# A change to a kernel

A Trainium2 kernel in Tile. Each change is traced through the code before it is run; then its result is given, and at the end why.

## The inputs

From the reference program:

~~~python
D_MODEL = 1024
BATCH = 1
SEQ = 128
DEPTH = 2
DEC_BATCH = 1
DEC_SEQ = 512
PAST_LEN = 128
GRID_W = 64
HEAD_DIM = 64
N_EVEN = (DEPTH + 1) // 2
N_ODD = DEPTH // 2
H_A = 8
Q_RANK = 256
KV_RANK = 128
NOPE_A = 64
ROPE_A = 32
V_A = 64
QK_A = NOPE_A + ROPE_A
H_B = 8
NA_ROWS = 8
NA_COLS = 16
H_C = 8
KV_C = 2
H_D = 8
KV_D = 2
SWA_HALF = 128
QBLOCK = 128
ROPE_THETA = 10000.0
EPS = 1e-6
NEG_INF = -1e30
EVEN_SPLITS = (Q_RANK, KV_RANK, ROPE_A, H_A * V_A, H_B * HEAD_DIM, H_B * HEAD_DIM, H_B * HEAD_DIM, H_B * HEAD_DIM)
EVEN_IN = sum(EVEN_SPLITS)
EVEN_MIX = H_A * V_A + H_B * HEAD_DIM
ODD_SPLITS = (H_C * HEAD_DIM, KV_C * HEAD_DIM, KV_C * HEAD_DIM, H_C * HEAD_DIM, H_D * HEAD_DIM, KV_D * HEAD_DIM, KV_D * HEAD_DIM, H_D * HEAD_DIM)
ODD_IN = sum(ODD_SPLITS)
ODD_MIX = H_C * HEAD_DIM + H_D * HEAD_DIM
kernel_name = 'hybrid_diffusion_prefix_trunk_step'
~~~

The reference program's inputs, by name, type and shape:

~~~text
x_prompt: float32 [1, 128, 1024]
x_sample: float32 [1, 512, 1024]
cache_mla_ckv: float32 [1, 1, 128, 128]
cache_mla_krope: float32 [1, 1, 128, 32]
cache_na_k: float32 [1, 1, 8, 128, 64]
cache_na_v: float32 [1, 1, 8, 128, 64]
cache_gqa_k: float32 [1, 1, 2, 128, 64]
cache_gqa_v: float32 [1, 1, 2, 128, 64]
cache_swa_k: float32 [1, 1, 2, 128, 64]
cache_swa_v: float32 [1, 1, 2, 128, 64]
c: float32 [1, 1024]
c_ctx: float32 [1024]
norm_g: float32 [2, 1024]
w_mod: float32 [2, 1024, 3072]
b_mod: float32 [2, 3072]
w_in_even: float32 [1, 1024, 2976]
mla_qa_g: float32 [1, 256]
w_q_up: float32 [1, 256, 768]
mla_kva_g: float32 [1, 128]
w_kv_up: float32 [1, 128, 1024]
mla_q_g: float32 [1, 96]
mla_k_g: float32 [1, 96]
na_q_g: float32 [1, 64]
na_k_g: float32 [1, 64]
na_rpb: float32 [1, 8, 15, 31]
w_out_even: float32 [1, 1024, 1024]
w_in_odd: float32 [1, 1024, 2560]
gqa_q_g: float32 [1, 64]
gqa_k_g: float32 [1, 64]
swa_q_g: float32 [1, 64]
swa_k_g: float32 [1, 64]
swa_sink: float32 [1, 8]
w_out_odd: float32 [1, 1024, 1024]
~~~

## The kernel

This version passes the check below. Parts that the changes do not touch are left out, as marked.

~~~python
from contextlib import ExitStack
import numpy as np
import concourse.bass as bass
import concourse.tile as tile
from concourse import mybir
from concourse._compat import with_exitstack
F32 = mybir.dt.float32
F32R = mybir.dt.float32r
AF = mybir.ActivationFunctionType
OP = mybir.AluOpType
AX = mybir.AxisListType
PSUM = bass.MemoryType.PSUM
DRAM = bass.MemoryType.DRAM
D = 1024
EPS = 1e-6
BIG = 1e30
BB = (2900, 2950, 2600, 2950)
EFILL = 3750
BUDA = 1040
CF0, CF1 = 6000, 3250
BUDC0, BUDC1 = 2000, 1900
BUDD0, BUDD = 950, 1100
NGD = 2
NW, NRAW = 9, 4
C_G, C_B, C_NAQ, C_NAK, C_MQ, C_MK, N_COLS = 0, 16, 64, 65, 66, 67, 68
R_QA, R_KVA, R_NAK, R_MQ, R_MK = 0, 256, 384, 512, 576
R_GQ, R_GK, R_SQ, R_SK, R_SINK, N_ROWS = 640, 768, 896, 1024, 1152, 1160
@with_exitstack
def trunk_kernel(ctx: ExitStack, tc: tile.TileContext, a: dict):
    nc = tc.nc
    V, S, G, T = nc.vector, nc.scalar, nc.gpsimd, nc.tensor
    dma = nc.sync.dma_start
    def pool(name, side="left", bufs=1, space=None):
        kw = dict(name=name, bufs=bufs, reuse_waits="tile")
        if space is not None:
            kw["space"] = space
        else:
            kw["side"] = side
        return tc.alloc_tile_pool(**kw)
    psum = pool("psum", space=PSUM)
    def ps_s():
        return psum.tile([128, 2, 512], F32, tag="S", name="ps_s", bufs=2)
    def ps_t():
        return psum.tile([128, 512], F32, tag="T", name="ps_t", bufs=4)
    def f32(ap):
        return ap.bitcast(F32)
    const = pool("const")
    wp = pool("wp")
    ident = const.tile([128, 128], F32, name="ident")
    cols = const.tile([128, N_COLS], F32, name="cols")
    cT = const.tile([128, 8, 2], F32, name="cT")
    sc = const.tile([128, 8, 32], F32, name="sc")
    bs1 = const.tile([128, 16], F32, name="bs1")
    modS = const.tile([128, 2, 8, 2], F32, name="modS")
    modB = const.tile([128, 2, 8, 2], F32, name="modB")
    modG = const.tile([128, 2, 8, 2], F32, name="modG")
    gcol = const.tile([128, 4], F32, name="gcol")
    S.preload_act_table_set("natural_log_exp_and_others")
    dma(out=cT, in_=a["cT"])
    dma(out=cols, in_=a["cols"])
    dma(out=ident, in_=a["ident"])
    V.memset(sc, 0.0)
    ce = const.tile([128, 8, 2], F32, name="ce")
# ... lines 64 to 74 left out
    epsc = const.tile([128, 1], F32, name="epsc")
    V.memset(epsc, EPS)
    def rstd(p, ss, n, d, nm, bias=None):
        w = p.tile([128, n], F32, tag="rw" + nm, name="rw", bufs=2)
        y = p.tile([128, n], F32, tag="ry" + nm, name="ry", bufs=2)
        t = p.tile([128, n], F32, tag="rt" + nm, name="rt", bufs=2)
        S.activation(out=y, in_=ss, func=AF.Ln, scale=1.0 / d, bias=epsc if bias is None else bias)
        if bias is None:
            V.tensor_scalar(out=w, in0=ss, scalar1=-0.5 / d, scalar2=-0.5 * EPS, op0=OP.mult, op1=OP.add)
        else:
            V.tensor_scalar(out=w, in0=ss, scalar1=1.0 / d, scalar2=bias, op0=OP.mult, op1=OP.add)
            V.tensor_scalar(out=w, in0=w, scalar1=-0.5, scalar2=None, op0=OP.mult)
        hold["act"] = S.activation(out=y, in_=y, func=AF.Exp, scale=-0.5).ins
        if n == 1:
            V.scalar_tensor_tensor(out=t, in0=y, scalar=y, in1=w, op0=OP.mult, op1=OP.mult)
        else:
            V.tensor_tensor(out=t, in0=y, in1=y, op=OP.mult)
            V.tensor_tensor(out=t, in0=t, in1=w, op=OP.mult)
        V.scalar_tensor_tensor(out=y, in0=t, scalar=1.5, in1=y, op0=OP.add, op1=OP.mult)
        return y
    def seg(src, off, n, nseg=1, stride=0):
        X = src.shape[1]
        def f(k):
            return bass.AP(tensor=src.tensor, offset=src.offset + k * 128 * X + off,
                           ap=[[X, 128], [stride, nseg], [1, n]])
        return f
    we, wo = a["w_in_even"], a["w_in_odd"]
# ... lines 102 to 114 left out
    EARLY = (range(4, 8), range(4))
    LATE = (range(4), range(4, 8))
    def wo_pieces(l):
        return [("WO%d%d" % (l, hf), k) for ks in (EARLY[l], LATE[l]) for hf in range(2) for k in ks]
    pieces = [(c, k) for c in ("BP0", "BP1", "BP2", "BP3", "E0", "GA") for k in range(8)] + wo_pieces(0)
    pieces += [(c, k) for c in ("C1", "GC", "C2", "D1", "GD") for k in range(8)] + wo_pieces(1)
    raws, W = {}, {}
    st = {"load": 0, "conv": 0}
    def load_raw():
        i = st["load"]
        if i >= len(pieces):
            return
        st["load"] += 1
        c, k = pieces[i]
        f, ns, n = chunks[c]
        if i < 8:
            t = sp.tile([128, 512], F32, tag="raw0", name="raw0", bufs=8)
        else:
            t = wp.tile([128, 512], F32, tag="raw", name="raw", bufs=NRAW)
        hold["raw"] = dma(out=t[:, 0:ns * n].rearrange("p (s n) -> p s n", s=ns), in_=f(k)).ins
        raws[i] = t
    hold = {}
    def split_w(dst_hi, dst_lo, src, i):
        S.activation(out=dst_hi, in_=src, func=AF.Copy)
        (V if i % 2 else G).tensor_tensor(out=dst_lo, in0=src, in1=f32(dst_hi), op=OP.subtract)
    def after(key, f):
        with tc.issue_after(hold[key]):
            f()
    wextra = []
    def wtile():
        if wextra:
            p, nm, left = wextra[0]
            wextra[0] = (p, nm, left - 1)
            if left == 1:
                wextra.pop(0)
            return p.tile([128, 2, 512], F32R, name="%s%d" % (nm, left))
        return wp.tile([128, 2, 512], F32R, tag="W", name="W", bufs=NW)
    def conv(odd=None):
        i = st["conv"]
        if i >= len(pieces):
            return
        st["conv"] += 1
        c, k = pieces[i]
        _, ns, n = chunks[c]
        w = ns * n
        t = wtile()
        r = raws.pop(i)
        split_w(t[:, 0, 0:w], t[:, 1, 0:w], r[:, 0:w], i if odd is None else odd)
        W[c, k] = t
        if i >= 8:
            load_raw()
    PASS = ((0, 0), (0, 1), (1, 0))
    def wmod_load(p, l, c0s, n, bufs):
        t = p.tile([128, 8, len(c0s) * n], F32, tag="wm", name="wm", bufs=bufs)
        src = a["w_mod"]
        for i, c0 in enumerate(c0s):
            hold["wm"] = dma(out=t[:, :, i * n:(i + 1) * n],
                in_=bass.AP(tensor=src.tensor, offset=src.offset + l * D * 3 * D + c0,
                            ap=[[3 * D, 128], [128 * 3 * D, 8], [1, n]])).ins
        return t
    def matvec(wm, n, out, ps):
        for r in range(2):
            for g in range(4):
                T.matmul(ps[32 * g:32 * g + 32, 0:n], lhsT=sc[:, 4 * r + g, :], rhs=wm[:, 4 * r + g, 0:n],
                         start=(r == 0), stop=(r == 1))
        S.activation(out=out, in_=ps[:, 0:n], func=AF.Copy)
    def mod_cols(p, ms, ps):
        for u in range(2):
            T.transpose(ps[:, 128 * u:128 * u + 128], ms[:, 128 * u:128 * u + 128], ident)
        mc = p.tile([128, 2, 2], F32, tag="mc", name="mc", bufs=2)
        V.tensor_reduce(out=mc, in_=ps[:, 0:256].rearrange("p (u g v) -> p u v g", u=2, g=4)[:, :, 0:2], axis=AX.X, op=OP.add)
        return mc
    def mod_T(l, j, p, ms, ps):
        mc = mod_cols(p, ms, ps)
        V.tensor_scalar(out=modS[:, l, j, :], in0=mc[:, 0], scalar1=bs1[:, 8 * l + j:8 * l + j + 1],
                        scalar2=cols[:, C_G + 8 * l + j:C_G + 8 * l + j + 1], op0=OP.add, op1=OP.mult)
        V.tensor_scalar(out=modB[:, l, j, :], in0=mc[:, 1], scalar1=cols[:, C_B + 24 * l + j:C_B + 24 * l + j + 1],
                        scalar2=None, op0=OP.add)
    def mod_G(l, i, p, ms, ps):
        mc = mod_cols(p, ms, ps)
        for u in range(2):
            j = 2 * i + u
            V.tensor_scalar(out=modG[:, l, j, :], in0=mc[:, u],
                            scalar1=cols[:, C_B + 24 * l + 16 + j:C_B + 24 * l + 17 + j], scalar2=None, op0=OP.add)
    def gate_rows(l, p, which):
        gb = p.tile([128, 1024], F32, name="gb%d" % which)
        for h in range(2):
            ps = ps_t()
            for i in range(4):
                T.transpose(ps[:, 128 * i:128 * i + 128], modG[:, l, 4 * h + i, which:which + 1].to_broadcast([128, 128]),
                            ident)
            copy_ps(gb[:, 512 * h:512 * h + 512], ps)
        return gb
    def xrow(x, t, perm):
        if t == 4:
            return a["x_prompt"]
        src = a["x_sample"]
        if perm:
            return bass.AP(tensor=src.tensor, offset=src.offset + 16 * t * D, ap=[[D, 16], [64 * D, 8], [1, D]])
        return src[128 * t:128 * t + 128, :]
    def norm_rows(p, x):
        j = p.tile([128, 1024], F32, tag="junk", name="junk", bufs=1)
        ss = p.tile([128, 1], F32, tag="nss", name="nss", bufs=2)
        S.activation(out=j, in_=x, func=AF.Square, accum_out=ss)
        r = rstd(p, ss, 1, D, "n")
        V.tensor_scalar(out=x, in0=x, scalar1=r, scalar2=None, op0=OP.mult)
    def h_evac(hT, l, j, n0, n, ps, p, v, mix=False):
        sc_, sh_ = modS[:, l, j, v:v + 1], modB[:, l, j, v:v + 1]
        hi, lo = hT[:, j, 0, n0:n0 + n], hT[:, j, 1, n0:n0 + n]
        hold["h"] = S.activation(out=hi, in_=ps, func=AF.Identity, scale=sc_, bias=sh_).ins
        t = p.tile([128, n], F32, tag="h32_%d" % n, name="h32", bufs=2)
        if mix and j % 2:
            S.activation(out=t, in_=ps, func=AF.Identity, scale=sc_, bias=sh_)
        else:
            V.tensor_scalar(out=t, in0=ps, scalar1=sc_, scalar2=sh_, op0=OP.mult, op1=OP.add)
        (V if mix and j % 2 or l == 0 and j == 7 else G).tensor_tensor(out=lo, in0=t, in1=f32(hi), op=OP.subtract)
    def tok_units(hT, t, c, c0, c1, post, last):
        box = {}
        def unit(k0):
            def f():
                if k0 == 0:
                    box["ps"] = ps_t()
                ps = box["ps"]
                for k in (k0, k0 + 1):
                    for i, (x, y) in enumerate(PASS):
                        T.matmul(ps[:, 0:c1 - c0], lhsT=hT[:, k, x, 128 * t:128 * t + 128],
                                 rhs=W[c, k][:, y, c0:c1], start=(k == 0 and i == 0), stop=(k == 7 and i == 2))
                if last:
                    conv()
                    conv()
                if k0 == 6:
                    post(t, ps)
            return f
        return [(6 * (c1 - c0) / 2.4, unit(k)) for k in (0, 2, 4, 6)]
    def gate_units(hT, c, c0, dst, p, last, bufs=2):
        box = {}
        def unit(hf, k0):
            def f():
                if hf == 0 and k0 == 0:
                    box["g"] = dst()
                if k0 == 0:
                    box["ps"] = ps_t()
                ps, g = box["ps"], box["g"]
                for k in (k0, k0 + 1):
                    for i, (x, y) in enumerate(PASS):
                        T.matmul(ps[:, 0:320], lhsT=W[c, k][:, x, c0:c0 + 128],
                                 rhs=hT[:, k, y, 320 * hf:320 * hf + 320],
                                 start=(k == 0 and i == 0), stop=(k == 7 and i == 2))
                if last and hf == 1:
                    conv()
                    conv()
                if k0 == 6:
                    gs = g[:, 320 * hf:320 * hf + 320]
                    e = p.tile([128, 320], F32, tag="ge", name="ge", bufs=bufs)
                    S.activation(out=e, in_=ps[:, 0:320], func=AF.Exp, scale=-1.0)
                    S.activation(out=e, in_=e, func=AF.Ln, bias=1.0)
                    S.activation(out=e, in_=e, func=AF.Exp, scale=-1.0)
                    V.tensor_tensor(out=gs, in0=ps[:, 0:320], in1=e, op=OP.mult)
            return f
        return [(6 * 320 / 2.4, unit(hf, k)) for hf in range(2) for k in (0, 2, 4, 6)]
    filler = []
    credit = [0.0]
    def fill(ns):
        credit[0] += ns
        while filler and credit[0] > 0:
            c, f = filler.pop(0)
            f()
            credit[0] -= c
    def drain():
        fill(1e9)
        credit[0] = 0.0
    def emit(units):
        for _, f in units:
            f()
    evn = [0]
    def copy_ps(out, in_):
        evn[0] += 1
        if evn[0] % 2:
            V.tensor_copy(out, in_)
        else:
            S.activation(out=out, in_=in_, func=AF.Copy)
    def softmax_fin(P, den, n, w):
        V.reciprocal(out=den, in_=den)
        G.tensor_tensor(out=P, in0=P, in1=den[:, :, None].to_broadcast([128, n, w]), op=OP.mult)
    def gate_mul(y, o, g, perm):
        if perm:
            V.tensor_tensor(out=y.rearrange("p (r c) -> p c r", r=8), in0=o.rearrange("p (c r) -> p c r", r=8),
                            in1=g.rearrange("p (c r) -> p c r", r=8), op=OP.mult)
        else:
            V.tensor_tensor(out=y, in0=o, in1=g, op=OP.mult)
    BANDS = ((0, 3, 0, 768), (0, 4, 3, 256), (2, 6, 8, 384), (3, 6, 12, 0))
    def band_pair(p, Q, KH, KL, Vt, nb, sink, y, g, perm, budget, mid=None, late=False, pre=None):
        Ps, PT = {}, {}
        rden = p.tile([128, 4, 128], F32, tag="rden", name="rden", bufs=1) if late else None
        for e in range(2):
            PT[e] = p.tile([128, 15, 128], F32, tag="PT", name="PT", bufs=2)
        def scores(j):
# ... lines 312 to 318 left out
            for e in range(2):
                T.matmul(s[:, e, 0:w], lhsT=Q[e][:, qs], rhs=KH[e][:, 128 * b0:128 * b1], start=True, stop=False)
            for e in range(2):
                T.matmul(s[:, e, 0:w], lhsT=Q[e][:, qs], rhs=KL[e][:, 128 * b0:128 * b1], start=False, stop=True)
            P = p.tile([128, 2, 512], F32, tag="P", name="P", bufs=3)
            m = p.tile([128, 2], F32, tag="m", name="m", bufs=4)
            den = p.tile([128, 2], F32, tag="den", name="den", bufs=4)
# ... lines 326 to 341 left out
            if sink is not None:
                es = p.tile([128, 2], F32, tag="es", name="es", bufs=4)
# ... lines 344 to 359 left out
        def transp(j):
            P, w = Ps.pop(j)
            if j == 4:
# ... lines 363 to 365 left out
                pt = p.tile([128, 256], F32, tag="PTp", name="PTp", bufs=1)
# ... lines 367 to 374 left out
        def prompt_out(pt):
            ps = ps_t()
            for e in range(2):
                T.matmul(ps[64 * e:64 * e + 64, 0:128], lhsT=Vt("p", e), rhs=pt[:, 128 * e:128 * e + 128],
                         start=True, stop=True)
            V.tensor_tensor(out=y(512, 640), in0=ps[:, 0:128], in1=g[:, 512:640], op=OP.mult)
        def norm_gate():
            ps = ps_t()
            for j in range(4):
                T.transpose(ps[:, 128 * j:128 * j + 128], rden[:, j], ident)
            V.tensor_tensor(out=g[:, 0:512], in0=ps, in1=g[:, 0:512], op=OP.mult)
        def out():
            o = ps_t()
            parts = (("c", 0, 2, 0), ("c", 11, 2, 256), (0, 1, 2, 0), (1, 2, 3, 0), (2, 6, 3, 128), (3, 10, 2, 256))
            for i, (kc, i0, nj, q0) in enumerate(parts):
                for e in range(2):
                    T.matmul(o[64 * e:64 * e + 64, q0:q0 + 128 * nj], lhsT=Vt(kc, e),
                             rhs=PT[e][:, i0:i0 + 3 * (nj - 1) + 1:3, :], start=(i == 0), stop=(i == len(parts) - 1),
                             skip_group_check=True)
            gate_mul(y(0, 512), o, g[:, 0:512], perm)
        scores(4)
# ... lines 396 to 419 left out
    class Full:
        def __init__(self, p, npair, prep, score, Vt, y, gates, g0, perm, budget, tail=None):
            self.__dict__.update(locals())
            self.P, self.PT, self.Pp = {}, {}, {}
        def gate(self, i):
            return self.gates[self.g0 + i]
        def s_step(self, h, t):
# ... lines 427 to 429 left out
            P = p.tile([128, 640], F32, tag="P", name="P", bufs=4)
            m = p.tile([128, 1], F32, tag="m", name="m", bufs=4)
            den = p.tile([128, 1], F32, tag="den", name="den", bufs=4)
# ... lines 433 to 438 left out
        def p_step(self, i):
# ... lines 440 to 443 left out
            P = p.tile([128, 2, 128], F32, tag="Pp", name="Pp", bufs=1)
            m = p.tile([128, 2], F32, tag="mp", name="mp", bufs=2)
            den = p.tile([128, 2], F32, tag="denp", name="denp", bufs=2)
# ... lines 447 to 452 left out
        def t_step(self, h, t):
            p = self.p
            if t == 0:
                self.PT[h] = p.tile([128, 5, 512], F32, tag="PT", name="PT", bufs=2)
            PT = self.PT[h]
            P = self.P[h, t]
# ... lines 459 to 467 left out
        def pt_step(self, i):
            p = self.p
            P = self.Pp.pop(i)
# ... lines 471 to 473 left out
            pt = p.tile([128, 256], F32, tag="PTp", name="PTp", bufs=1)
            copy_ps(pt, ps[:, 0:256])
            ps = ps_t()
            for e in range(2):
                T.matmul(ps[64 * e:64 * e + 64, 0:128], lhsT=self.Vt(4, 2 * i + e), rhs=pt[:, 128 * e:128 * e + 128],
                         start=True, stop=True)
            V.tensor_tensor(out=self.y[i][:, 512:640], in0=ps[:, 0:128], in1=self.gate(i)[:, 512:640], op=OP.mult)
        def out(self, i):
            o = ps_t()
            for kc in range(5):
                for e in range(2):
                    T.matmul(o[64 * e:64 * e + 64, :], lhsT=self.Vt(kc if kc < 4 else 5, 2 * i + e),
                             rhs=self.PT[2 * i + e][:, kc, :], start=(kc == 0), stop=(kc == 4))
            gate_mul(self.y[i][:, 0:512], o, self.gate(i)[:, 0:512], self.perm)
        def run(self):
# ... lines 489 to 491 left out
            LAG = 2
# ... lines 493 to 515 left out
    def hi_lo(p, hi, lo, src, gain=None):
        if gain is None:
            S.activation(out=hi, in_=src, func=AF.Copy)
            V.tensor_tensor(out=lo, in0=src, in1=f32(hi), op=OP.subtract)
        else:
            S.activation(out=hi, in_=src, func=AF.Copy, scale=gain)
            V.scalar_tensor_tensor(out=lo, in0=src, scalar=gain, in1=f32(hi), op0=OP.mult, op1=OP.subtract)
    def acopy(out, in_, gain=None):
        if gain is None:
            S.activation(out=out, in_=in_, func=AF.Copy)
        else:
            S.activation(out=out, in_=in_, func=AF.Copy, scale=gain)
    def lo_of(out, src, hi, gain=None):
        if gain is None:
            V.tensor_tensor(out=out, in0=src, in1=f32(hi), op=OP.subtract)
        else:
            V.scalar_tensor_tensor(out=out, in0=src, scalar=gain, in1=f32(hi), op0=OP.mult, op1=OP.subtract)
    def q_stack(Q, e, ps, c0, c1, gain):
        a0, a1 = 64 * e, 64 * e + 64
        b0, b1 = 64 - 64 * e, 128 - 64 * e
        gn = None if gain is None else gain[a0:a1]
        acopy(Q[a0:a1, c0:c1], ps[a0:a1], gn)
        lo_of(Q[b0:b1, c0:c1], ps[a0:a1], Q[a0:a1, c0:c1], gn)
    def k_dup(K, e, dst, src, gain=None):
        a0, a1 = 64 * e, 64 * e + 64
        gn = None if gain is None else gain[a0:a1]
        for h0 in (0, 64):
            acopy(dst(K[h0:h0 + 64]), src[a0:a1], gn)
    def transposes(ps, srcs):
        for i, s in enumerate(srcs):
            w = s.shape[1]
            T.transpose(ps[0:w, 128 * i:128 * i + 128], s, ident)
# ... lines 548 to 550 left out
    hT = hp.tile([128, 8, 2, 640], F32R, name="hT")
    yAt = y0.tile([128, 4, 640], F32, name="yAt")
    yBt = yBp.tile([128, 4, 640], F32, name="yBt")
    upraw = yAt.rearrange("p a n -> p (a n)")
    yA = [yAt[:, i, :] for i in range(4)]
    yB = [yBt[:, i, :] for i in range(4)]
    gA = []
    gB = []
    def new_gB():
        gB.append(bp.tile([128, 640], F32, tag="gB", name="gB", bufs=2))
        return gB[-1]
    def new_gA():
        gA.append(ga.tile([128, 640], F32, tag="gA", name="gA", bufs=4))
        return gA[-1]
    sp = pool("start")
    wms = {}
    def start_load(q):
        wms[q] = wmod_load(sp, 0, (1024 + 256 * q, 256 * q), 256, 3)
    xs = []
    for t in range(5):
        x = sp.tile([128, 1024], F32, name="x%d" % t)
        dma(out=x, in_=xrow(None, t, True))
        xs.append(x)
    for q in range(4):
        start_load(q)
        load_raw()
        load_raw()
    for _ in range(NRAW):
        load_raw()
    for t in range(5):
        norm_rows(sp, xs[t])
    def start_mod(q):
        ps, pc = ps_t(), ps_t()
        ms = sp.tile([128, 512], F32, tag="ms", name="ms", bufs=2)
        matvec(wms.pop(q), 512, ms, ps)
        for u in range(4):
            T.transpose(pc[:, 128 * u:128 * u + 128], ms[:, 128 * u:128 * u + 128], ident)
        mc = sp.tile([128, 4, 2], F32, tag="mc", name="mc", bufs=2)
        V.tensor_reduce(out=mc, in_=pc.rearrange("p (u g v) -> p u v g", u=4, g=4)[:, :, 0:2], axis=AX.X, op=OP.add)
        for i in range(2):
            j = 2 * q + i
            V.tensor_scalar(out=modS[:, 0, j, :], in0=mc[:, i], scalar1=bs1[:, j:j + 1],
                            scalar2=cols[:, C_G + j:C_G + j + 1], op0=OP.add, op1=OP.mult)
            V.tensor_scalar(out=modB[:, 0, j, :], in0=mc[:, 2 + i], scalar1=cols[:, C_B + j:C_B + j + 1],
                            scalar2=None, op0=OP.add)
    def start_h(j):
        pa, pb = ps_t(), ps_t()
        for t in range(4):
            T.transpose(pa[:, 128 * t:128 * t + 128], xs[t][:, 128 * j:128 * j + 128], ident)
        T.transpose(pb[:, 0:128], xs[4][:, 128 * j:128 * j + 128], ident)
        h_evac(hT, 0, j, 0, 512, pa, sp, 0)
        h_evac(hT, 0, j, 512, 128, pb[:, 0:128], sp, 1)
    acc = [ps_s(), ps_s(), ps_t()]
    accs = [acc[0][:, 0], acc[0][:, 1], acc[1][:, 0], acc[1][:, 1], acc[2]]
    def start_proj(j):
        for i, (x, y) in enumerate(PASS):
            for t in range(5):
                T.matmul(accs[t][:, 0:384], lhsT=hT[:, j, x, 128 * t:128 * t + 128], rhs=W["BP0", j][:, y, 0:384],
                         start=(j == 0 and i == 0), stop=(j == 7 and i == 2), skip_group_check=True)
    def start_proj_last():
        for t in range(5):
            for i, (x, y) in enumerate(PASS):
                T.matmul(accs[t][:, 0:384], lhsT=hT[:, 7, x, 128 * t:128 * t + 128], rhs=W["BP0", 7][:, y, 0:384],
                         start=False, stop=(i == 2), skip_group_check=True)
    for j in range(8):
        if j % 2 == 0:
            start_mod(j // 2)
        start_h(j)
        conv()
        if j > 0:
            start_proj(j - 1)
    start_proj_last()
    for _ in range(NW - 8):
        conv()
    sp.release()
    e0p = pool("e0p", side="right")
    bp = pool("bp")
    naK = bp.tile([128, 4, 128], F32, name="naK")
    naV = bp.tile([128, 512], F32, name="naV")
    maskB = bp.tile([128, 896], F32, name="maskB")
    nakrow = bp.tile([128, 128], F32, name="nakrow")
    rows = a["rows"]
    KLB = [bp.tile([128, 896], F32R, name="KLB%d" % e) for e in range(2)]
    for e in range(2):
        G.memset(f32(KLB[e])[64 - 64 * e:128 - 64 * e, :], 0.0)
    def brow(t, r0, n):
        dma(out=t, in_=bass.AP(tensor=rows.tensor, offset=rows.offset + r0, ap=[[0, 128], [1, n]]))
    dma(out=naK, in_=a["nakT"])
    dma(out=naV, in_=a["nav"])
    dma(out=maskB, in_=a["maskB"])
    brow(nakrow, R_NAK, 128)
    qk, vv = {}, {}
    def b_new(p):
        qk[p] = bp.tile([128, 5, 256], F32, tag="qk", name="qk", bufs=1)
        vv[p] = bp.tile([128, 5, 128], F32, tag="vv", name="vv", bufs=2)
    def b_cache(p):
        kn = bp.tile([128, 128], F32, tag="kn", name="kn", bufs=1)
        G.tensor_tensor(out=kn, in0=qk[p][:, 4, 128:256], in1=nakrow, op=OP.mult)
        dma(out=a["new_na_k"][2 * p:2 * p + 2].rearrange("h t d -> t h d"),
            in_=kn.rearrange("t (h d) -> t h d", h=2))
        dma(out=a["new_na_v"][2 * p:2 * p + 2].rearrange("h t d -> t h d"),
            in_=vv[p][:, 4, :].rearrange("t (h d) -> t h d", h=2))
    def b_post(p):
        def f(t, ps):
            S.activation(out=vv[p][:, t, :], in_=ps[:, 256:384], func=AF.Copy)
            q = qk[p][:, t, :]
            V.tensor_copy(q, ps[:, 0:256])
            sq = bp.tile([128, 256], F32, tag="sq", name="sq", bufs=2)
            S.activation(out=sq, in_=q, func=AF.Square)
            ss = bp.tile([128, 4], F32, tag="ss", name="ss", bufs=2)
            V.tensor_reduce(out=ss, in_=sq.rearrange("p (h d) -> p h d", h=4), axis=AX.X, op=OP.add)
            r = rstd(bp, ss, 4, 64, "b")
            qv = q.rearrange("p (h d) -> p h d", h=4)
            G.tensor_tensor(out=qv, in0=qv, in1=r[:, :, None].to_broadcast([128, 4, 64]), op=OP.mult)
            if t == 4:
                b_cache(p)
        return f
    def b_prep(p):
        gq, gk = gcol[:, 0:1], gcol[:, 1:2]
        Q, KH = [], []
        for e in range(2):
            Q.append(bp.tile([128, 640], F32R, tag="Q", name="Q", bufs=2))
            KH.append(bp.tile([128, 896], F32R, tag="KH", name="KH", bufs=2))
# ... lines 674 to 693 left out
    def b_bias(p):
        nb = []
        for e in range(2):
            r = bp.tile([128, 384], F32, tag="rpb", name="rpb", bufs=2)
            dma(out=r, in_=a["rpbT"][2 * p + e])
            t = bp.tile([128, 1152], F32, tag="nb", name="nb", bufs=2)
# ... lines 700 to 703 left out
            G.tensor_tensor(out=t[:, 896:1152], in0=maskB[:, 640:896], in1=r[:, 128:384], op=OP.subtract)
            nb.append(t)
        return nb
    erow = e0p.tile([128, 384], F32, name="erow")
    kr = e0p.tile([128, 6, 32], F32, name="kr")
    lats = {}
    def e0_post(t, ps):
        j = bp.tile([128, 256], F32, tag="sq", name="sq", bufs=2)
        ss = e0p.tile([128, 2], F32, tag="ess2", name="ess2", bufs=2)
        S.activation(out=j, in_=ps[:, 0:256], func=AF.Square, scale=1.0 / 16, accum_out=ss[:, 0:1])
        S.activation(out=j[:, 0:128], in_=ps[:, 256:384], func=AF.Square, scale=128 ** -0.5, accum_out=ss[:, 1:2])
        S.activation(out=kr[:, t, :], in_=ps[:, 384:416], func=AF.Copy)
        r = rstd(e0p, ss, 2, 1, "l")
        l = e0p.tile([128, 384], F32, tag="lat", name="lat", bufs=5)
        V.scalar_tensor_tensor(out=l[:, 0:256], in0=ps[:, 0:256], scalar=r[:, 0:1], in1=erow[:, 0:256],
                               op0=OP.mult, op1=OP.mult)
        V.scalar_tensor_tensor(out=l[:, 256:384], in0=ps[:, 256:384], scalar=r[:, 1:2], in1=erow[:, 256:384],
                               op0=OP.mult, op1=OP.mult)
        if t == 4:
            dma(out=a["new_mla_ckv"], in_=l[:, 256:384])
            dma(out=a["new_mla_krope"], in_=kr[:, 4, :])
        lats[t] = l
    with tc.issue_after(hold["raw"]):
        brow(erow, R_QA, 384)
        dma(out=kr[:, 5, :], in_=a["krope_c"])
        dma(out=upraw[:, 0:1024], in_=a["w_kv_up"])
        for k in range(2):
            dma(out=upraw[:, 1024 + 768 * k:1792 + 768 * k], in_=a["w_q_up"][128 * k:128 * k + 128, :])
    b_new(0)
    sq0 = bp.tile([128, 5, 256], F32, tag="PT", name="sq0", bufs=2)
    ss0 = bp.tile([128, 20], F32, name="ss0")
# ... lines 735 to 739 left out
    r0 = rstd(bp, ss0, 20, 64, "b0")
    hold0 = hold["act"]
    for z, t0, n in groups:
        holdn = V.tensor_tensor(out=qk[0][:, t0:t0 + n].rearrange("p t (h d) -> p t h d", d=64),
                        in0=z[:, :, 0:256].rearrange("p t (h d) -> p t h d", d=64),
                        in1=r0[:, 4 * t0:4 * (t0 + n)].rearrange("p (t h) -> p t h", h=4)[:, :, :, None].to_broadcast([128, n, 4, 64]),
                        op=OP.mult).ins
    for z, t0, n in groups:
        S.activation(out=vv[0][:, t0:t0 + n], in_=z[:, :, 256:384], func=AF.Copy)
    b_cache(0)
    for p in range(4):
        if p == 0:
            u = gate_units(hT, "BP%d" % p, 384, new_gB, bp, True)
            with tc.issue_after(holdn):
                emit(u[:-4])
            with tc.issue_after(hold0), tc.issue_after(holdn):
                emit(u[-4:])
        nb = b_bias(p)
        prep = b_prep(p)
        if p > 0:
            emit(gate_units(hT, "BP%d" % p, 384, new_gB, bp, True))
        if p < 3:
            b_new(p + 1)
# ... lines 763 to 767 left out
        def Vt(kc, e, p=p):
            if kc == "c":
                return naV[:, 128 * p + 64 * e:128 * p + 64 * e + 64]
            return vv[p][:, 4 if kc == "p" else kc, 64 * e:64 * e + 64]
        band_pair(bp, *prep, Vt, nb, None, lambda c0, c1, p=p: yB[p][:, c0:c1], gB[p], True, BB[p])
        drain()
    bp.release()
    ga = pool("ga")
    at = pool("at")
    Aq = at.tile([128, 5, 8, 96], F32, name="Aq")
    Ak = at.tile([128, 6, 8, 96], F32, name="Ak")
    Av = at.tile([128, 6, 8, 64], F32, name="Av")
    ep = pool("ep")
    wq = ep.tile([128, 2, 2, 768], F32R, name="wq")
    wkv = ep.tile([128, 2, 1024], F32R, name="wkv")
    ropeE = ep.tile([128, 2, 5, 32], F32, name="ropeE")
    tabs = ep.tile([128, 4, 5, 32], F32, name="tabs")
    krow = ep.tile([128, 128], F32, name="krow")
    ckT = ep.tile([128, 128], F32, name="ckT")
    ck2 = ep.tile([128, 2, 128], F32R, name="ck2")
    dma(out=ropeE, in_=a["ropeE"])
    brow(krow, R_MQ, 128)
    dma(out=ckT, in_=a["ckvT"])
    for i in range(4):
        base, r0 = ropeE[:, i % 2], (i // 2) * 64 + (i % 2) * 32
        G.tensor_tensor(out=tabs[:, i], in0=base, in1=krow[:, None, r0:r0 + 32].to_broadcast([128, 5, 32]), op=OP.mult)
    split_w(wkv[:, 0, :], wkv[:, 1, :], upraw[:, 0:1024], 0)
    for k in range(2):
        split_w(wq[:, k, 0, :], wq[:, k, 1, :], upraw[:, 1024 + 768 * k:1792 + 768 * k], 1)
    hi_lo(ep, ck2[:, 0, :], ck2[:, 1, :], ckT)
    krs = ep.tile([128, 6], F32, name="krs")
    def e_rope_k(t):
        j = ep.tile([128, 32], F32, tag="kj", name="kj", bufs=2)
        S.activation(out=j, in_=kr[:, t, :], func=AF.Square, accum_out=krs[:, t:t + 1])
        V.tensor_scalar(out=krs[:, t:t + 1], in0=krs[:, t:t + 1], scalar1=1.0 / 96, scalar2=EPS, op0=OP.mult, op1=OP.add)
        rot = ep.tile([128, 32], F32, tag="rot", name="rot", bufs=2)
        tt = min(t, 4)
        V.tensor_tensor(out=rot, in0=kr[:, t, :], in1=tabs[:, 2, tt, :], op=OP.mult)
        if t < 4:
            m2 = ep.tile([128, 32], F32, tag="m2", name="m2", bufs=2)
            V.tensor_tensor(out=m2[:, 0:16], in0=kr[:, t, 16:32], in1=tabs[:, 3, tt, 0:16], op=OP.mult)
            V.tensor_tensor(out=m2[:, 16:32], in0=kr[:, t, 0:16], in1=tabs[:, 3, tt, 16:32], op=OP.mult)
            V.tensor_tensor(out=rot, in0=rot, in1=m2, op=OP.add)
        return rot
    def e_kv(t, lhs):
        ps = ps_s()
        for u in range(2):
            for i, (x, y) in enumerate(PASS):
                hold["mm"] = T.matmul(ps[:, u, :], lhsT=lhs(x), rhs=wkv[:, y, 512 * u:512 * u + 512], start=(i == 0),
                                      stop=(i == 2)).ins
        rot = e_rope_k(t)
        pv = ps.rearrange("p u (h x) -> p (u h) x", x=128)
        V.tensor_copy(Ak[:, t, :, 0:64], pv[:, :, 0:64])
        S.activation(out=Av[:, t], in_=pv[:, :, 64:128], func=AF.Copy)
        sq = ep.tile([128, 8, 96], F32, tag="esq", name="esq", bufs=1)
        S.activation(out=sq[:, :, 0:64], in_=pv[:, :, 0:64], func=AF.Square)
        ss = ep.tile([128, 8], F32, tag="ess", name="ess", bufs=2)
# ... lines 825 to 830 left out
    def e_q(t, LT):
# ... lines 832 to 839 left out
        sq = ep.tile([128, 8, 96], F32, tag="esq", name="esq", bufs=1)
# ... lines 841 to 843 left out
        ss = ep.tile([128, 8], F32, tag="ess", name="ess", bufs=2)
# ... lines 845 to 852 left out
        m1 = ep.tile([128, 8, 32], F32, tag="qm1", name="qm1", bufs=1)
        m2 = ep.tile([128, 8, 32], F32, tag="qm2", name="qm2", bufs=1)
# ... lines 855 to 859 left out
    def e_up(t):
        l = lats.pop(t)
        ps = ps_t()
        transposes(ps, [l[:, 128 * i:128 * i + 128] for i in range(3)])
        LT = ep.tile([128, 2, 384], F32R, tag="LT", name="LT", bufs=1)
        hi_lo(ep, LT[:, 0, :], LT[:, 1, :], ps[:, 0:384])
        e_q(t, LT)
        e_kv(t, lambda x: LT[:, x, 256:384])
# ... lines 868 to 874 left out
    tail = gate_units(hT, "GA", 384, new_gA, ep, False, 1)
    after("mm", lambda: emit(tail))
    after("act", lambda: [conv() for _ in range(8)])
    ep.release()
    e0p.release()
    hp.release()
    ap = pool("ap")
    partd = pool("partd", space=DRAM)
    parts = [partd.tile([640, 1024], F32, name="part%d" % l) for l in range(2)]
    def split_y(p, yt, src, t, i):
        r = S.activation(out=yt[:, :, 0, :], in_=src[:, :, 128 * t:128 * t + 128], func=AF.Copy).ins
        (V if i % 2 else G).tensor_tensor(out=yt[:, :, 1, :], in0=src[:, :, 128 * t:128 * t + 128],
                                          in1=f32(yt[:, :, 0, :]), op=OP.subtract)
        return r
    def part_units(l, src, p):
        out = []
        for t in range(5):
            for hf in range(2):
                box = {}
                def unit(u, t=t, hf=hf, box=box):
                    def f():
                        if u == 0:
                            if hf == 0:
                                yts[t] = p.tile([128, 4, 2, 128], F32R, tag="ytp", name="ytp", bufs=2)
                                split_y(p, yts[t], src, t, t)
                            box["ps"] = ps_t()
                        ps = box["ps"]
                        for i in (2 * u, 2 * u + 1):
                            k = EARLY[l][i]
                            for j, (x, y) in enumerate(PASS):
                                T.matmul(ps, lhsT=yts[t][:, i, x, :], rhs=W["WO%d%d" % (l, hf), k][:, y, :],
                                         start=(i == 0 and j == 0), stop=(i == 3 and j == 2))
                            if t == 4:
                                conv()
                        if u == 1:
                            c = p.tile([128, 512], F32, tag="part", name="part", bufs=2)
                            copy_ps(c, ps)
                            dma(out=parts[l][128 * t:128 * t + 128, 512 * hf:512 * hf + 512], in_=c)
# ... lines 913 to 916 left out
    def mod_units(p, l, what):
        out = []
        for i in range(4 if what == "gate" else 8):
            box = {}
            def ld(i=i, box=box):
                if what == "gate":
                    box["wm"] = wmod_load(p, l, (2048 + 256 * i,), 256, 2)
                else:
                    box["wm"] = wmod_load(p, l, (1024 + 128 * i, 128 * i), 128, 2)
            def mv(i=i, box=box):
                box["ms"] = p.tile([128, 256], F32, tag="ms", name="ms", bufs=2)
                matvec(box["wm"], 256, box["ms"], ps_t())
            def tr(i=i, box=box):
                (mod_G if what == "gate" else mod_T)(l, i, p, box["ms"], ps_t())
            out.append((ld, mv, tr))
        return out
    mods = mod_units(ap, 0, "gate") + mod_units(ap, 1, "ss") + mod_units(ap, 1, "gate")
    mods[0][0]()
    mods[1][0]()
    for i, (ld, mv, tr) in enumerate(mods):
        def f(i=i, mv=mv):
            mv()
            if i + 2 < len(mods):
                mods[i + 2][0]()
        filler += [(1000, f), (250, tr)]
    AK = {}
    gmq, gmk = gcol[:, 2:3], gcol[:, 3:4]
    def a_prep(h):
        H = ap.tile([96, 11 * 128], F32R, tag="AH", name="AH", bufs=2)
        L = ap.tile([96, 11 * 128], F32R, tag="AL", name="AL", bufs=2)
        p1, p2 = ps_t(), ps_t()
        transposes(p1, [Ak[:, t, h, :] for t in range(4)])
        hi_lo(ap, H[:, 0:512], L[:, 0:512], p1[0:96], gmk[0:96])
        transposes(p2, [Aq[:, t, h, :] for t in range(4)])
        hi_lo(ap, H[:, 768:1280], L[:, 768:1280], p2[0:96], gmq[0:96])
        p3 = ps_t()
        transposes(p3, [Ak[:, 5, h, :], Ak[:, 4, h, :], Aq[:, 4, h, :]])
        hi_lo(ap, H[:, 512:768], L[:, 512:768], p3[0:96, 0:256], gmk[0:96])
        hi_lo(ap, H[:, 1280:1408], L[:, 1280:1408], p3[0:96, 256:384], gmq[0:96])
        AK[h] = (H, L)
    def a_score(h, t, s):
        t_ = AK[h]
        if t == 4:
            for i, (x, y) in enumerate(PASS):
                T.matmul(s, lhsT=t_[x][:, 1280:1408], rhs=t_[y][:, 640:768], start=(i == 0), stop=(i == 2))
            return
        for i, (x, y) in enumerate(PASS):
            for u in range(2):
                T.matmul(s[:, u, 0:320], lhsT=t_[x][:, 768 + 128 * t:896 + 128 * t], rhs=t_[y][:, 320 * u:320 * u + 320],
                         start=(i == 0), stop=(i == 2))
# ... lines 967 to 974 left out
    def out_proj(l, src, p, xin, start, half, done):
        ysp, xres, pres, gbs = {}, {}, {}, []
        def split(t):
            ysp[t] = p.tile([128, 4, 2, 128], F32R, tag="yt", name="yt", bufs=2 if l else 3)
            split_y(p, ysp[t], src, t, t + 1)
        def load(t):
            q = ldp if l or t % 2 == 0 else p
            x = q.tile([128, 1024], F32, tag="xres", name="xres", bufs=5 if l else 1)
            dma(out=x, in_=xin(t))
            xres[t] = x
            x = q.tile([128, 1024], F32, tag="pres", name="pres", bufs=5 if l else 1)
            dma(out=x, in_=parts[l][128 * t:128 * t + 128, :])
            pres[t] = x
            if t == 0:
                return
            G.tensor_tensor(out=x, in0=x, in1=gbs[int(t == 4)], op=OP.mult)
            hold["x"] = G.tensor_tensor(out=xres[t], in0=xres[t], in1=x, op=OP.add).ins
# ... lines 992 to 1000 left out
        for t in range(5):
# ... lines 1002 to 1007 left out
            for hf in range(2):
# ... lines 1009 to 1014 left out
                tmp = p.tile([128, 512], F32, tag="otmp", name="otmp", bufs=1)
# ... lines 1016 to 1030 left out
    hT1 = hp.tile([128, 8, 2, 640], F32R, name="hT1")
    x1d = pool("x1d", space=DRAM)
    x1 = x1d.tile([640, 1024], F32, name="x1")
# ... lines 1034 to 1036 left out
    ropeO = cp1.tile([128, 2, 5, 64], F32, name="ropeO")
    orow = cp1.tile([128, 520], F32, name="orow")
    nsink = cp1.tile([128, 8], F32, name="nsink")
    qscale = cp1.tile([128, 1], F32, name="qscale")
    kvC = cp1.tile([128, 5, 256], F32, name="kvC")
    V.memset(qscale, -(64 ** -0.5))
    gC, gD = [], []
    def new_g(lst):
        def f():
            lst.append(cp.tile([128, 640], F32, tag="g", name="g", bufs=4))
            return lst[-1]
        return f
    otabs = {}
    def tables(i):
        t = cp1.tile([128, 2, 5, 64], F32, tag="tab%d" % (i % 2), name="tab", bufs=1)
        for u in range(2):
            r0 = 128 * i + 64 * u
            G.tensor_tensor(out=t[:, u], in0=ropeO[:, u], in1=orow[:, None, r0:r0 + 64].to_broadcast([128, 5, 64]),
                            op=OP.mult)
        otabs[i] = t
    def rope_o(m1, m2, x, n, t, tab):
        def tb(u, c0, c1):
            return tab[:, u, t, None, c0:c1].to_broadcast([128, n, c1 - c0])
        V.tensor_tensor(out=m1, in0=x, in1=tb(0, 0, 64), op=OP.mult)
        if t < 4:
            for i in range(2):
                V.tensor_tensor(out=m2[:, :, 32 * i:32 * i + 32], in0=x[:, :, 32 - 32 * i:64 - 32 * i],
                                in1=tb(1, 32 * i, 32 * i + 32), op=OP.mult)
    def norm_rope(t, ps, parts):
        n = sum(x[0] for x in parts)
        sq = cp1.tile([128, 6, 64], F32, tag="sq", name="sq", bufs=1)
        m1 = cp1.tile([128, 6, 64], F32, tag="m1", name="m1", bufs=1)
        m2 = cp1.tile([128, 6, 64], F32, tag="m2", name="m2", bufs=1)
        S.activation(out=sq[:, 0:n], in_=heads(ps[:, 0:64 * n]), func=AF.Square)
        h = 0
        for k, tab, _ in parts:
            rope_o(m1[:, h:h + k], m2[:, h:h + k], heads(ps[:, 64 * h:64 * (h + k)]), k, t, tab)
            h += k
        ss = cp1.tile([128, 8], F32, tag="ss", name="ss", bufs=2)
# ... lines 1076 to 1080 left out
        for k, _, dst in parts:
# ... lines 1082 to 1084 left out
    def new_qt(p, bufs):
        return p.tile([128, 5, 256], F32, tag="qt", name="qt", bufs=bufs)
    def heads(z):
        return z.rearrange("p (h d) -> p h d", d=64)
    def kv_out(kv, kname, vname):
        for nm, c0 in ((kname, 0), (vname, 128)):
            dma(out=a[nm].rearrange("h t d -> t h d"), in_=heads(kv[:, 4, c0:c0 + 128]))
    def cpost(qdst, kv, gq, gk, names):
        def f(t, ps):
            acopy(kv[:, t, 128:256], ps[:, 384:512])
            norm_rope(t, ps, ((4, otabs[gq], heads(qdst[:, t, :])), (2, otabs[gk], heads(kv[:, t, 0:128]))))
            if t == 4:
                kv_out(kv, *names)
        return f
    def dpost(dsts):
        def f(t, ps):
            for i, d in enumerate(dsts):
                norm_rope(t, ps[:, 256 * i:256 * i + 256], ((4, otabs[2], heads(d[:, t, :])),))
        return f
    def q_prep(src, i):
        Q = [cp.tile([128, 640], F32R, tag="Q", name="Q", bufs=4) for _ in range(2)]
        pq, pp = ps_t(), ps_t()
        transposes(pq, [src[:, t, 128 * i:128 * i + 128] for t in range(4)])
        transposes(pp, [src[:, 4, 128 * i:128 * i + 128]])
        for e in range(2):
            q_stack(Q[e], e, pq, 0, 512, qscale)
            q_stack(Q[e], e, pp[:, 0:128], 512, 640, qscale)
        return Q
    def k_prep(kv, ctx_k, front):
        KH = [cp.tile([128, 896], F32R, tag="KH", name="KH", bufs=2) for _ in range(2)]
        KL = [cp.tile([128, 896], F32R, tag="KL", name="KL", bufs=2) for _ in range(2)]
# ... lines 1116 to 1129 left out
    def l1_start():
        dma(out=ropeO, in_=a["ropeO"])
        brow(orow, R_GQ, 520)
        V.tensor_scalar(out=nsink, in0=orow[:, 512:520], scalar1=-1.0, scalar2=None, op0=OP.mult)
        after("x", lambda: [tables(i) for i in range(2)])
    def l1_half(t, hf, x):
        if hf == 0:
            xns[t] = (op.tile([128, 1024], F32, tag="xn", name="xn", bufs=3),
                      op.tile([128, 2], F32, tag="nss2", name="nss2", bufs=2))
        cs = slice(512 * hf, 512 * hf + 512)
        r = S.activation(out=xns[t][0][:, cs], in_=x[:, cs], func=AF.Square, accum_out=xns[t][1][:, hf:hf + 1])
        if (t, hf) == (0, 1):
            hold["sq"] = r.ins
            after("sq", lambda: [conv(1) for _ in range(3)])
    def l1_norm(t, x):
        dma(out=x1[128 * t:128 * t + 128, :], in_=x)
        xn, ss2 = xns.pop(t)
        ss = op.tile([128, 1], F32, tag="nss", name="nss", bufs=2)
        V.tensor_tensor(out=ss, in0=ss2[:, 0:1], in1=ss2[:, 1:2], op=OP.add)
        r = rstd(op, ss, 1, D, "n")
        hold["xn"] = V.tensor_scalar(out=xn, in0=x, scalar1=r, scalar2=None, op0=OP.mult).ins
        if t == 0:
            with tc.issue_after(hold["xn"]), tc.issue_after(hold["act"]):
                for _ in range(4):
                    conv(1)
        pend.append((t, xn))
    def l1_h():
        t, xn = pend.pop(0)
        v = int(t == 4)
        for q in range(2):
            ps = ps_t()
            for i in range(4):
                j = 4 * q + i
                T.transpose(ps[:, 128 * i:128 * i + 128], xn[:, 128 * j:128 * j + 128], ident)
            for i in range(4):
                h_evac(hT1, 1, 4 * q + i, 128 * t, 128, ps[:, 128 * i:128 * i + 128], op, v, True)
    pend = []
    def l1_c1(t):
        emit(tok_units(hT1, t, "C1", 0, 512, cpost(qc[0], kvC, 0, 1, ("new_gqa_k", "new_gqa_v")), False))
    def l1_done(t, x):
        l1_norm(t, x)
        if len(pend) > 2:
            l1_h()
        if t > 2:
            l1_c1(t - 3)
# ... lines 1175 to 1185 left out
    ctxk = cp.tile([128, 2, 128], F32, name="ctxk")
    ctxv = cp.tile([128, 2, 128], F32, name="ctxv")
    kvD = cp.tile([128, 5, 256], F32, name="kvD")
    dma(out=ctxk[:, 0, :], in_=a["gkT"])
    dma(out=ctxk[:, 1, :], in_=a["skT"])
    dma(out=ctxv[:, 0, :], in_=a["gv"])
    dma(out=ctxv[:, 1, :], in_=a["sv"])
# ... lines 1193 to 1204 left out
    def c_score(h, t, s):
        kvh, q = h // 4, Qc[h]
        qs = slice(128 * t, 128 * t + 128)
        if t == 4:
            T.matmul(s, lhsT=q[:, qs], rhs=KHc[kvh][:, 768:896], start=True, stop=False)
            T.matmul(s, lhsT=q[:, qs], rhs=KLc[kvh][:, 768:896], start=False, stop=True)
            return
        for u in range(2):
            T.matmul(s[:, u, 0:320], lhsT=q[:, qs], rhs=KHc[kvh][:, 128 + 320 * u:448 + 320 * u], start=True, stop=False)
        for u in range(2):
            T.matmul(s[:, u, 0:320], lhsT=q[:, qs], rhs=KLc[kvh][:, 128 + 320 * u:448 + 320 * u], start=False, stop=True)
    def Vc(kc, h):
        c0 = 64 * (h // 4)
        if kc == 5:
            return ctxv[:, 0, c0:c0 + 64]
        return kvC[:, kc, 128 + c0:192 + c0]
    def c_half(i, budget, tail):
        def prep(h):
            if h % 2 == 0 and 4 * i + h not in Qc:
                Qc[4 * i + h], Qc[4 * i + h + 1] = q_prep(qc[i], h // 2)
        Full(c2, 2, prep, lambda h, t, s: c_score(4 * i + h, t, s), lambda kc, h: Vc(kc, 4 * i + h),
             [yCt[:, 2 * i + j, :] for j in range(2)], gC, 2 * i, False, budget, tail).run()
# ... lines 1227 to 1239 left out
    dma(out=maskD, in_=a["maskD"])
# ... lines 1241 to 1246 left out
    def d_start():
        drain()
        hp.release()
        wx2 = pool("wx2")
        y1d = pool("y1d")
        dp = pool("dp")
        wextra.append((wx2, "Wd", 3))
        yd.extend((y1d.tile([128, 4, 640], F32, name="yDt"), dp, y1d, wx2))
        for _ in range(3):
            conv()
        filler.extend(part_units(1, yCt, dp))
    for p in range(4):
        def Vt(kc, e, p=p):
            c0 = 64 * (p // 2)
            if kc == "c":
                return ctxv[:, 1, c0:c0 + 64]
            return kvD[:, 4 if kc == "p" else kc, 128 + c0:192 + c0]
        def mid(p=p):
            if p < 3:
                nxt.append(q_prep(qd[(p + 1) // 2], (p + 1) % 2))
# ... lines 1267 to 1277 left out
    def l1_out(t, hf, x):
        cs = slice(512 * hf, 512 * hf + 512)
        dma(out=a["y_prompt"][:, cs] if t == 4 else a["y_sample"][128 * t:128 * t + 128, cs], in_=x[:, cs])
# ... lines 1281 to 1283 left out
_OUTS = [("y_prompt", (128, 1024)), ("y_sample", (512, 1024)), ("new_mla_ckv", (128, 128)), ("new_mla_krope", (128, 32)),
         ("new_na_k", (8, 128, 64)), ("new_na_v", (8, 128, 64)), ("new_gqa_k", (2, 128, 64)), ("new_gqa_v", (2, 128, 64)),
         ("new_swa_k", (2, 128, 64)), ("new_swa_v", (2, 128, 64))]
_SHAPES = [(1, 128, 1024), (1, 512, 1024), (1, 1, 128, 128), (1, 1, 128, 32), (1, 1, 8, 128, 64), (1, 1, 8, 128, 64),
           (1, 1, 2, 128, 64), (1, 1, 2, 128, 64), (1, 1, 2, 128, 64), (1, 1, 2, 128, 64)]
def _constants():
    out = {"ident": np.eye(128, dtype=np.float32)}
    def rope(rot, perm):
# ... lines 1292 to 1300 left out
        C = np.concatenate([c, c], -1).reshape(4, 128, rot)
        Z = np.concatenate([-s, s], -1).reshape(4, 128, rot)
# ... lines 1303 to 1321 left out
def kernel(**inputs):
# ... lines 1323 to 1328 left out
    A = _constants()
# ... lines 1330 to 1364 left out
    for name, v in A.items():
        v = ca(v)
        arrays["in_" + name] = v
        args[name] = nc.dram_tensor("in_" + name, v.shape, _mybir.dt.from_np(v.dtype), kind="ExternalInput").ap()
    for name, shape in _OUTS:
        args[name] = nc.dram_tensor("out_" + name, shape, F32, kind="ExternalOutput").ap()
# ... lines 1371 to 1375 left out
~~~

## The check

Each version is built for the chip and then run in the instruction-level simulator with its race detector on. The run must end, and the outputs must be finite and agree with the reference within bounds. A version can fail by a data race, a semaphore race, a deadlock, NaN or inf, wrong values, a read of memory that it has not written, or a refusal by the build. The simulator fills memory that was never written with NaN and refuses most reads of bytes that still belong to an earlier tile. Tile gives a tile its slot at its first write; tiles of one tag take their slots in the order in which the code first writes them, while other ready work may be reordered; a deadlock over slots is found when the kernel is built. The race detector takes semaphore waits and drains, with what follows from them, as order. Queue order serves between TensorE's matmuls and transposes, except in the row-tile case below; on another engine it does not order a compute instruction's write after an earlier compute instruction's read, whatever the distance. It also counts as data races, when nothing orders them, two engines on one PSUM bank and 32-partition quadrant, reads included; two matmuls from different row tiles of one tiling mode into one bank and quadrant; and two Pool instructions in which different Q7 cores both read or both write the same 16 partitions, the cores being counted from each operand's start partition. A wait on an engine's compute instruction covers its earlier compute instructions. Most reads of SBUF or PSUM bytes last written under another tensor's name are refused, padding included.

## Change 1, to the kernel above

~~~diff
--- before.py
+++ after.py
@@ -127,8 +127,8 @@
         st["load"] += 1
         c, k = pieces[i]
         f, ns, n = chunks[c]
-        if i < 8:
-            t = sp.tile([128, 512], F32, tag="raw0", name="raw0", bufs=8)
+        if NRAW <= i < 8:
+            t = yBt.rearrange("p a n -> p (a n)")[:, 512 * (i - NRAW):512 * (i - NRAW) + 512]
         else:
             t = wp.tile([128, 512], F32, tag="raw", name="raw", bufs=NRAW)
         hold["raw"] = dma(out=t[:, 0:ns * n].rearrange("p (s n) -> p s n", s=ns), in_=f(k)).ins
@@ -161,7 +161,9 @@
         r = raws.pop(i)
         split_w(t[:, 0, 0:w], t[:, 1, 0:w], r[:, 0:w], i if odd is None else odd)
         W[c, k] = t
-        if i >= 8:
+        if i < 4:
+            after("raw", load_raw)
+        elif i >= 8:
             load_raw()
     PASS = ((0, 0), (0, 1), (1, 0))
     def wmod_load(p, l, c0s, n, bufs):
@@ -213,7 +215,7 @@
             return bass.AP(tensor=src.tensor, offset=src.offset + 16 * t * D, ap=[[D, 16], [64 * D, 8], [1, D]])
         return src[128 * t:128 * t + 128, :]
     def norm_rows(p, x):
-        j = p.tile([128, 1024], F32, tag="junk", name="junk", bufs=1)
+        j = yBt.rearrange("p a n -> p (a n)")[:, 1536:2560]
         ss = p.tile([128, 1], F32, tag="nss", name="nss", bufs=2)
         S.activation(out=j, in_=x, func=AF.Square, accum_out=ss)
         r = rstd(p, ss, 1, D, "n")
@@ -565,20 +567,27 @@
     sp = pool("start")
     wms = {}
     def start_load(q):
-        wms[q] = wmod_load(sp, 0, (1024 + 256 * q, 256 * q), 256, 3)
-    xs = []
-    for t in range(5):
-        x = sp.tile([128, 1024], F32, name="x%d" % t)
-        dma(out=x, in_=xrow(None, t, True))
-        xs.append(x)
+        wms[q] = wmod_load(sp, 0, (1024 + 256 * q, 256 * q), 256, 4)
+    xl = sp.tile([128, 4, 1024], F32, name="xl")
+    xp = sp.tile([128, 1024], F32, name="xp")
+    xs = [xl[:, t, :] for t in range(4)] + [xp]
+    dma(out=xp, in_=xrow(None, 4, True))
+    src = a["x_sample"]
+    for r in range(8):
+        dma(out=xl[r::8], in_=bass.AP(tensor=src.tensor, offset=src.offset + 64 * r * D, ap=[[D, 16], [16 * D, 4], [1, D]]))
+    for t in (4, 0, 1, 2, 3):
+        norm_rows(sp, xs[t])
     for q in range(4):
-        start_load(q)
-        load_raw()
-        load_raw()
-    for _ in range(NRAW):
-        load_raw()
-    for t in range(5):
-        norm_rows(sp, xs[t])
+        if q == 1:
+            start_load(q)
+        if q < 2:
+            load_raw()
+            load_raw()
+        if q != 1:
+            start_load(q)
+        if q >= 2:
+            load_raw()
+            load_raw()
     def start_mod(q):
         ps, pc = ps_t(), ps_t()
         ms = sp.tile([128, 512], F32, tag="ms", name="ms", bufs=2)
@@ -616,7 +625,7 @@
         if j % 2 == 0:
             start_mod(j // 2)
         start_h(j)
-        conv()
+        after("h", conv)
         if j > 0:
             start_proj(j - 1)
     start_proj_last()
@@ -648,8 +657,8 @@
         G.tensor_tensor(out=kn, in0=qk[p][:, 4, 128:256], in1=nakrow, op=OP.mult)
         dma(out=a["new_na_k"][2 * p:2 * p + 2].rearrange("h t d -> t h d"),
             in_=kn.rearrange("t (h d) -> t h d", h=2))
-        dma(out=a["new_na_v"][2 * p:2 * p + 2].rearrange("h t d -> t h d"),
-            in_=vv[p][:, 4, :].rearrange("t (h d) -> t h d", h=2))
+        hold["nav"] = dma(out=a["new_na_v"][2 * p:2 * p + 2].rearrange("h t d -> t h d"),
+                          in_=vv[p][:, 4, :].rearrange("t (h d) -> t h d", h=2)).ins
     def b_post(p):
         def f(t, ps):
             S.activation(out=vv[p][:, t, :], in_=ps[:, 256:384], func=AF.Copy)
@@ -723,12 +732,6 @@
             dma(out=a["new_mla_ckv"], in_=l[:, 256:384])
             dma(out=a["new_mla_krope"], in_=kr[:, 4, :])
         lats[t] = l
-    with tc.issue_after(hold["raw"]):
-        brow(erow, R_QA, 384)
-        dma(out=kr[:, 5, :], in_=a["krope_c"])
-        dma(out=upraw[:, 0:1024], in_=a["w_kv_up"])
-        for k in range(2):
-            dma(out=upraw[:, 1024 + 768 * k:1792 + 768 * k], in_=a["w_q_up"][128 * k:128 * k + 128, :])
     b_new(0)
     sq0 = bp.tile([128, 5, 256], F32, tag="PT", name="sq0", bufs=2)
     ss0 = bp.tile([128, 20], F32, name="ss0")
@@ -747,6 +750,12 @@
     for z, t0, n in groups:
         S.activation(out=vv[0][:, t0:t0 + n], in_=z[:, :, 256:384], func=AF.Copy)
     b_cache(0)
+    with tc.issue_after(hold["nav"]):
+        brow(erow, R_QA, 384)
+        dma(out=kr[:, 5, :], in_=a["krope_c"])
+        dma(out=upraw[:, 0:1024], in_=a["w_kv_up"])
+        for k in range(2):
+            dma(out=upraw[:, 1024 + 768 * k:1792 + 768 * k], in_=a["w_q_up"][128 * k:128 * k + 128, :])
     for p in range(4):
         if p == 0:
             u = gate_units(hT, "BP%d" % p, 384, new_gB, bp, True)
~~~

### Trace

1. The hunks, in order.
 - `load_raw`: pieces 4 to 7 go into 512-column views of `yBt`; pieces 0 to 3 use tag "raw" (4 slots in `wp`); tag "raw0" disappears.
 - `conv`: for `i < 4` it calls `after("raw", load_raw)`; for 4 to 7 nothing; from 8 on, as before.
 - `norm_rows`: the junk output becomes `yBt` columns 1536:2560.
 - Start: "wm" has 4 slots; x becomes `xl` [128,4,1024] and `xp`; eight strided DMAs fill `xl`; norms precede the weight loads; the loads are reordered.
 - The start loop calls `after("h", conv)`.
 - `b_cache` records `hold["nav"]`.
 - The loads of `erow`, `kr[:, 5]` and `upraw` move behind `b_cache(0)`, queued after "nav" in place of "raw".

2. Piece counting. q=0 loads 0 and 1, q=1 loads 2 and 3, q=2 loads 4 and 5, q=3 loads 6 and 7. Could a `conv` pop a piece that is not loaded? Conv 0 loads piece 8, conv 1 loads 9, conv 2 loads 10, conv 3 loads 11. Convs 4 to 7 load none. The loop `range(NW - 8)` runs one conv, i=8, which pops 8 and loads 12. The old code stood at 12 loaded pieces before conv 8 too, so from there on the sequence is identical.

3. Slots of "raw". First writes run 0, 1, 2, 3, then 8, 9, 10, 11, 12. Piece 8 needs the slot of piece 0, whose readers are the two instructions of `split_w` in conv 0. They are emitted before `load_raw` in that same conv. Piece 12 needs piece 8's slot, read by conv 8, again emitted first. Every slot wait points backwards.

4. Views of `yBt`. Its 4*640 = 2560 columns hold piece 4 at 0:512, piece 5 at 512:1024, piece 6 at 1024:1536, piece 7 at 1536:2048. The junk covers 1536:2560, so it overlaps piece 7. Can a Square overwrite weights? All five `norm_rows` calls precede `load_raw` of piece 7 in the text, so the DMA is a write after the Squares' writes on the same tile, and Tile makes it wait for the ScalarE instructions. Nobody reads the junk. The Squares wait on x loads, queued earlier on SP. The overlap is ordered in the harmless direction.

5. Later use of `yBt`. The printed output writes are `y(0,512)` and `y(512,640)`, through `yB[p][:, c0:c1]`, in `band_pair`. Could they land before conv 4 to 7 has read the raw data? Those convs are emitted in the start loop under the same tile, so write-after-read dependencies are recorded across engines. Both halves of each row of 640 columns are written before `yBt` is used as attention output; the bytes keep one tensor name, so the rule on another tensor's bytes is not touched. `yBt` is allocated before `sp`, and releasing `sp` leaves it alone. The closure name `yBt` is bound before the first `load_raw`.

6. The x mapping. Old: partition p = 8c + r of tile t holds token 16t + c + 64r. New: `xl[r::8]` gives partitions r, r+8, ..., r+120, index c of 16; source offset 64r, c step 1, t step 16: token 64r + c + 16t. First: r=0, c=0, t=0 gives token 0 either way. Middle: r=3, c=5, t=2 gives partition 43 and token 192+5+32 = 229; the old form gives 32+5+192 = 229. Last: partition 127, t=3 gives 448+15+48 = 511. All 128 partitions are covered by the eight DMAs.

7. Legality of that destination. The Trainium skill's DMA page warns against later dims that step partitions. Here the partition step of 8 is in dim 0; the later dims, 4 and 1024, stay inside the row of 4096 elements. The one-row-step rule on its SBUF page is stated for compute engines, and those read `xl[:, t, :]` with step one. Source and destination are both F32 and have shape 16x4x1024, so no cast is needed on SP.

8. Does the norm wait for all eight DMAs? `norm_rows` reads every partition of `xl[:, t, :]`, so each of the eight writes overlaps it and becomes a dependency. Among themselves the writes touch disjoint partitions; an extra wait would cost only time. The in-place multiply on `x` follows the Square and precedes the TensorE transposes by tile history.

9. Small tiles in the norm. "nss" and the rstd tags have 2 slots for 5 calls; each call finishes with its own y before a third needs the slot. Order 4,0,1,2,3 changes no value. Successive Squares write one junk region from one ScalarE queue, a write after write that Tile tracks.

10. "wm" with 4 slots holds q=0 to 3 without reuse. Space in `sp`: one slot is 8*512*4 = 16 KiB. Gone are 16 KiB of raw0 and 4 KiB of junk; added is one 16 KiB slot. Net 4 KiB less.

11. `after("h", conv)`. `hold["h"]` is set in `start_h(j)` just before. The edge binds only conv's ScalarE Copy, behind an earlier ScalarE instruction. The nested `after("raw", load_raw)` binds an SP DMA behind piece 7, then 8, 9, 10. Could this close a cycle with `start_h`? `start_h(j)` needs PSUM, modS and xs, none of which depend on conv j; `start_proj(j - 1)` needs W from conv j-1, emitted before. No edge goes forward.

12. The moved loads. `hold["nav"]` is written by `b_cache(0)`, called one line above. The DMA waits for `vv[0]`, which needs only the start accumulators. Who reads `erow` first? `e0_post`, for chunk E0, whose units can only come after the E0 convs, that is after the BP pieces. `kr[:, 5]` is read in `e_rope_k`, `upraw` in the `split_w` calls, both after `bp.release()`. Lines 735 to 739 and 763 to 767 are left out; the former feed `ss0`, the latter stand after the new location. No read is overtaken. The later raw loads on SP are emitted behind these DMAs, which wait on nothing that needs them.

13. New outer names. `src` and `r` at function level: the printed helpers bind their own (`seg`, `wmod_load`, `conv`, `norm_rows`), so none captures the new ones. PSUM tiles and matmul flags are unchanged.

14. Weighing. The riskiest access is the DMA of piece 7 over the junk columns; it is closed by the norm loop standing before the q loop, on one tracked tile. Next is the strided `xl[r::8]`, closed by the token arithmetic and the dim-0 partition step. No fault was found, so the forecast is that the check is met; the remaining risk lies in left-out lines and in the builder's handling of a stepped partition slice.

Verdict before the run: it passes the check (chance of passing: 88 in 100).

### Result

The version passed the check. It also gave the right result on a Trainium2 chip.

## Why change 1 passed

A near version produced NaN or inf:

~~~text
NonfiniteError: dt.float32@ps_t_620_set:[[512, 128], [1, 320]]_acted has 8508 nonfinite elements, 20.771484375%
~~~

From that version to this one:

~~~diff
--- before.py
+++ after.py
@@ -576,4 +576,6 @@
     for r in range(8):
         dma(out=xl[r::8], in_=bass.AP(tensor=src.tensor, offset=src.offset + 64 * r * D, ap=[[D, 16], [16 * D, 4], [1, D]]))
+    for t in (4, 0, 1, 2, 3):
+        norm_rows(sp, xs[t])
     for q in range(4):
         if q == 1:
@@ -587,6 +589,4 @@
             load_raw()
             load_raw()
-    for t in (4, 0, 1, 2, 3):
-        norm_rows(sp, xs[t])
     def start_mod(q):
         ps, pc = ps_t(), ps_t()
~~~

The tight spot is `yBt`. `norm_rows` now writes its unread squares to columns 1536:2560. Piece 7 of the raw weights, index 3 after `NRAW`, lands in 1536:2048. The 512 shared columns are safe only because `for t in (4, 0, 1, 2, 3): norm_rows(sp, xs[t])` stands before the `q` loop. The Squares write first, then the DMA replaces them, and conv 7 reads weights. Both are writes to one tile, so Tile makes the later one wait (its dependency tracking includes write after write).

The near version differs in that placement alone: the norms follow the loads. Tile then orders the Squares after the DMA. Conv 7 reads squares of the last normed tile as `W["BP0", 7]`, with no race to report. Those bytes feed the start projection and, through columns 384:512, the first gate. The message names a `ps_t` tile read as 128 partitions by 320 columns by an activation; 8508 of 40960 elements are nonfinite, 20.77%. That fits `S.activation(out=e, in_=ps[:, 0:320], func=AF.Exp, scale=-1.0)`, likely overflowing on large negative values. The message does not name the overwritten bytes; that link comes from the code.

The trace in hindsight. The forecast was right. Step 4 decided it: it found the junk over piece 7 and closed it by the norm loop standing before the load of piece 7, which is exactly what the near version undoes. The recount agrees: pieces 4 to 7 fill columns 0:2048, twelve pieces are loaded before conv 8, partition 43 of tile 2 holds token 229, and `sp` shrinks by 4 KiB. The pass settles the doubt left in step 14 about the builder and the stepped slice `xl[r::8]`, on the chip as well. Step 12 rested partly on left-out lines, for `ss0` and the place of the last omitted block.

To carry over. When a scratch output nobody reads is moved into a buffer that also receives staged data, intersect the column ranges and check that every scratch write stands before the load, or after the last read of the staged data, in program order; Tile keeps that order, right or wrong, so the mistake shows as bad values and not as a race.
